# A change to a kernel

A Trainium2 kernel in raw Bass. Each change is traced through the code before it is run; then its result is given, and at the end why.

## The inputs

From the reference program:

~~~python
D_MODEL = 1024
BATCH = 1
SEQ = 512
DEPTH = 1
DEC_BATCH = 1
DEC_SEQ = 32
PAST_LEN = 256
CHUNK = 64
N_META = 16
ROPE_THETA = 500000.0
EPS = 1e-6
QBLOCK = 128
A_HEADS = 8
A_NOPE = 64
A_ROPE = 32
A_V = 64
A_QRANK = 256
A_KVRANK = 128
A_SCALE = (A_NOPE + A_ROPE) ** -0.5
B_HEADS = 8
B_HEAD_DIM = 64
B_ROT = B_HEAD_DIM // 4
B_SCALE = B_HEAD_DIM ** -0.5
IDX_HEADS = 8
IDX_DIM = 64
IDX_ROT = IDX_DIM // 4
IDX_TOPK = 256
IDX_W_SCALE = (IDX_HEADS * IDX_DIM) ** -0.5
PEER_HEADS = 8
PEER_DKEY = 128
N_KEYS = 128
N_EXPERTS = N_KEYS * N_KEYS
PEER_TOPK = 16
PEER_BLOCK = 256
IN_SPLITS = (A_QRANK, A_KVRANK, A_ROPE, B_HEADS * B_HEAD_DIM, B_HEAD_DIM, B_HEAD_DIM,
             IDX_HEADS * IDX_DIM, IDX_HEADS, IDX_DIM, D_MODEL, D_MODEL)
IN_COLS = A_QRANK + A_KVRANK + A_ROPE + B_HEADS * B_HEAD_DIM + 2 * B_HEAD_DIM + IDX_HEADS * IDX_DIM + IDX_HEADS + IDX_DIM + 2 * D_MODEL
kernel_name = 'hybrid_mla_dsa_peer_stream_step'
~~~

The reference program's inputs, by name, type and shape:

~~~text
x_prompt: float32 [1, 512, 1024]
x_sample: float32 [1, 32, 1024]
cache_a_latent: float32 [1, 1, 256, 128]
cache_a_kpe: float32 [1, 1, 256, 32]
cache_b_k: float32 [1, 1, 256, 64]
cache_b_v: float32 [1, 1, 256, 64]
cache_b_idx_k: float32 [1, 1, 256, 64]
meta_tokens: float32 [16, 1024]
ln1_g: float32 [1, 1024]
w_in: float32 [1, 1024, 3688]
a_q_norm_g: float32 [1, 256]
a_kv_norm_g: float32 [1, 128]
a_w_uq: float32 [1, 256, 768]
a_w_ukv: float32 [1, 128, 1024]
a_qk_g: float32 [1, 2, 96]
b_qk_g: float32 [1, 2, 64]
w_o_a: float32 [1, 512, 1024]
w_o_b: float32 [1, 512, 1024]
w_out: float32 [1, 1024, 1024]
ln2_g: float32 [1, 1024]
peer_wq: float32 [1, 1024, 1024]
peer_subkeys: float32 [1, 8, 2, 128, 64]
peer_u: float32 [1, 16384, 1024]
peer_v: float32 [1, 16384, 1024]
~~~

## The kernel

This version passes the check below. Parts that the changes do not touch are left out, as marked.

~~~python
import numpy as np
import concourse.bass as bass
from concourse import mybir
F32 = mybir.dt.float32
F32R = mybir.dt.float32r
BF16 = mybir.dt.bfloat16
U32 = mybir.dt.uint32
ALU = mybir.AluOpType
ACT = mybir.ActivationFunctionType
AX_X = mybir.AxisListType.X
P = 128
D = 1024
DC = D // P
SEQ, DEC, META, PAST = 512, 32, 16, 256
TOK = SEQ + DEC + META
NQ = SEQ + DEC
NT = 5
# ... lines 18 to 43 left out
assert PJ * 4 == COLS and PJ <= 512
NKEY = 128
PH = 8
TOPE = 16
SLOTS = PH * TOPE
HALF = NQ // 2
# ... lines 50 to 69 left out
class Plan:
    def __init__(self, nc, at):
        self.nc, self.at = nc, at
    def __call__(self, name, shape, dt=F32):
        size = int(np.prod(shape[1:])) * (2 if dt == BF16 else 4)
        size = (size + 31) // 32 * 32
        t = self.nc.alloc_sbuf_tensor_at(name, shape, dt, offset=self.at)
        self.at += size
        return t
# ... lines 79 to 90 left out
def project(nc, io, m, sem):
    pl = Plan(nc, m.temps)
# ... lines 93 to 114 left out
    assert pl.at <= m.end
    ident = m.ident
    psum = lambda name, shape: nc.psum_tensor(name, shape, F32)
    with psum("ps_x", [P, DC, P]) as ps_x, psum("ps_pj", [P, 2, 512]) as ps_pj, \
# ... lines 119 to 124 left out
        s_step = sem("a_step")
# ... lines 126 to 147 left out
        s_out = [sem("a_out0"), sem("a_out1")]
# ... lines 149 to 153 left out
        index = {g: n for n, g in enumerate(groups)}
# ... lines 155 to 158 left out
        before = {6: 5, 0: 6, 1: 0, 2: 1, 3: 2, 4: 3}
# ... lines 160 to 162 left out
        def _(sp):
# ... lines 164 to 181 left out
            for t in range(NT):
# ... lines 183 to 187 left out
                for dst, c0, n in ((0, C_KV, KVRANK), (1, C_KPE, ROPE), (2, C_B + 2 * HD * H, HD),
                                   (3, C_BV, HD), (4, C_B + 2 * HD * H + HD, HD)):
                    if t < 4:
                        sp.dma_start(io.new_p[dst][META + P * t:META + P * (t + 1), :],
                                     buf[:, c0:c0 + n]).then_inc(s_out[t % 2], 16)
                    else:
                        sp.dma_start(io.new_s[dst][:, :], buf[0:DEC, c0:c0 + n]).then_inc(s_out[0], 16)
                        sp.dma_start(io.new_p[dst][0:META, :],
                                     buf[DEC:DEC + META, c0:c0 + n]).then_inc(s_out[0], 16)
            sp.wait_ge(s_out[0], 16 * 5 * 4)
            sp.wait_ge(s_out[1], 16 * 5 * 2)
# ... lines 199 to 205 left out
        def _(act):
# ... lines 207 to 213 left out
            def proj_out(t, quarters):
                r = rows_of(t)
                for c in quarters:
                    act.wait_ge(s_proj, 4 * t + c + 1)
                    if c == 0 and t >= 2:
                        act.wait_ge(s_out[t % 2], 16 * 5 * (t // 2))
                        act.wait_ge(s_tr, index[(t - 2, "pair", 2)] + 1)
                    nc.scalar.copy(pr[t % 2][0:r, PJ * c:PJ * (c + 1)],
                                   ps_pj[0:r, c % 2, 0:PJ]).then_inc(s_pr, 1)
            def tr_out(key):
                t, kind, g = key
                n = index[key]
# ... lines 226 to 251 left out
            def mm_out(t, kind):
                r = rows_of(t) if t < NT else P
                for j in range(2):
                    act.wait_ge(s_mm, mm_index[(t, kind, j)] + 1)
                    if kind == "q":
                        if j == 0 and t:
                            act.wait_ge(s_tr, index[(t - 1, "q", 1)] + 1)
# ... lines 259 to 261 left out
                    else:
                        if j == 0 and t in before:
                            act.wait_ge(s_tr, index[(before[t], "k", 1)] + 1)
# ... lines 265 to 269 left out
            def root_rows(t):
                lo = 0 if t < NT else 16
                root(s_ms_q, s_rt_q, turn_of[t] + 1, stq[:, 2, lo:24], stq[:, 1, lo:24])
# ... lines 273 to 303 left out
        def _(dve):
            step = Chain(dve)
            v = nc.vector
            for j, (n, lo, hi) in enumerate(((QRANK, 0, 1), (KVRANK, 1, 2), (ROPE, 2, 3), (HD, 3, 12))):
                v.memset(inv_n[:, lo:hi], 1.0 / n)
# ... lines 309 to 387 left out
            def qk_norm(t):
# ... lines 389 to 391 left out
                lo = 0 if new else 16
# ... lines 393 to 406 left out
                step(v.reciprocal(stq[:, 2, lo:24], stq[:, 2, lo:24]), s_step)
# ... lines 408 to 437 left out
        def _(pe):
# ... lines 439 to 458 left out
            def turn(key):
                t, kind, g = key
                n = index[key]
# ... lines 462 to 503 left out
            for t in range(NT):
                turn((t, "lat", 0))
                pe.wait_ge(s_trc, index[(t, "lat", 0)] + 1)
# ... lines 507 to 518 left out
def attend(nc, io, m, sem):
    pl = Plan(nc, m.temps)
    m.oab = pl("oab", [P, NT, 2, H * AV])
    m.sg = pl("sg", [P, 2, DC, NQ])
    m.after_attend = pl.at
    wg = [pl(f"wg{i}", [P, DC, P]) for i in range(2)]
    vm = pl("vm", [META, H * AV + HD])
    biasA = pl("biasA", [P, KPROMPT])
    biasB = pl("biasB", [P, KPROMPT])
    score = pl("score", [P, KPROMPT])
    rel = [pl(f"rel{i}", [P, KPROMPT]) for i in range(2)]
    logit = [pl(f"logit{i}", [P, KPROMPT]) for i in range(3)]
    prob = [pl(f"prob{i}", [P, KPROMPT]) for i in range(3)]
    probT = [pl(f"probT{i}", [P, NT, P]) for i in range(2)]
    best = pl("best", [P, 8])
    mx = pl("mx", [P, 3, 2])
    total = pl("total", [P, 2, 2, H])
    inv = pl("inv", [P, H])
    assert pl.at <= m.end
    ident = m.ident
    units = [(t, kind, h) for t in range(NT) for kind in ("index", "mla", "dsa") for h in range(H)]
    N = len(units)
    number = {u: n for n, u in enumerate(units)}
    att = [n for n, u in enumerate(units) if u[1] != "index"]
    att_no = {n: i for i, n in enumerate(att)}
    idx_no = {n: i for i, n in enumerate(n for n, u in enumerate(units) if u[1] == "index")}
    TURN, VALUES, LAG = 2, 3, 3
    gates = [(g // 2, g % 2) for g in range(4 * DC)]
    gate_at = {2 * g: g for g in range(len(gates))}
    assert 2 * len(gates) < number[(3, "index", 0)]
    def keys(t):
        return (0, META + P * (t + 1)) if t < 4 else (KPROMPT, PAST + DEC)
    def blocks(t):
        if t < 4:
            return [(META + P * j, P, j) for j in range(t + 1)] + [(0, META, None)]
        return [(0, P, 5), (P, P, 6), (PAST, DEC, 4)]
    def value(kind, h, r, j):
        if kind == "mla":
            return m.va[0:r, j, h, :] if j is not None else vm[0:r, AV * h:AV * (h + 1)]
        return m.vb[0:r, j, :] if j is not None else vm[0:r, H * AV:]
    def halves(buf, t):
        q, nk = queries_of(t), keys(t)[1]
        return buf[0:q, 0:nk].rearrange("p (a k) -> p a k", a=2)
    psum = lambda name, shape: nc.psum_tensor(name, shape, F32)
    with psum("ps_sc", [P, 2, 2, 512]) as ps_sc, psum("ps_pt", [P, 4, P]) as ps_pt, \
            psum("ps_o", [P, 2, 512]) as ps_o, psum("ps_g", [P, 512]) as ps_g, nc.Block() as block:
        s_wg = [sem("b_wg0"), sem("b_wg1")]
        s_gate = sem("b_gate")
        s_gatec = sem("b_gatec")
        s_vm = sem("b_vm")
        s_step = sem("b_step")
# ... lines 570 to 589 left out
        def wait_consumed(eng, n):
            if n in idx_no:
                eng.wait_ge(s_rel, idx_no[n] + 1)
            else:
                eng.wait_ge(s_logit, att_no[n] + 1)
        @block.tensor
        def _(pe):
# ... lines 597 to 612 left out
            def turn(n):
                t, kind, h = units[n]
                q, i = queries_of(t), att_no[n]
                pe.wait_ge(s_prob, i + 1)
                if t == 3 and h == 0:
                    pe.wait_ge(s_gatec, len(gates))
# ... lines 619 to 621 left out
            def values(n):
                t, kind, h = units[n]
                q, i = queries_of(t), att_no[n]
# ... lines 625 to 635 left out
            def gate(g):
                i, hf = gates[g]
# ... lines 638 to 641 left out
                for k in range(DC):
                    ins = nc.tensor.matmul(ps_g[:, 0:HALF], wg[i % 2][:, k, :], m.ht[:, k, HALF * hf:HALF * (hf + 1)],
                                           start=(k == 0), stop=(k == DC - 1))
                ins.then_inc(s_gate, 1)
            for n in range(N + VALUES):
                if n < N:
                    scores(n)
                if n - VALUES in att_no:
                    values(n - VALUES)
                if n - TURN in att_no:
                    turn(n - TURN)
                if n in gate_at:
                    gate(gate_at[n])
        @block.scalar
        def _(act):
            def unit(n):
                t, kind, h = units[n]
                q = queries_of(t)
                if kind == "index":
# ... lines 661 to 667 left out
                i, x = att_no[n], 0 if kind == "mla" else 1
                act.wait_ge(s_max, i + 1)
                if i >= 3:
                    act.wait_ge(s_pt, i - 2)
                if h == 0 and t >= 2:
                    act.wait_ge(s_o, 2 * (t - 2) + 1 + x)
                nk = keys(t)[1]
                nc.scalar.activation(prob[i % 3][0:q, 0:nk], logit[i % 3][0:q, 0:nk], ACT.Exp,
                                     bias=mx[0:q, i % 3, 1:2], scale=A_SCALE if x == 0 else B_SCALE,
                                     accum_out=total[0:q, t % 2, x, h:h + 1]).then_inc(s_prob, 1)
            def turned(n):
                t, kind, h = units[n]
                q, i = queries_of(t), att_no[n]
                act.wait_ge(s_pt, i + 1)
                if i >= 2:
                    act.wait_ge(s_pv, i - 1)
                bl = blocks(t)
                full = sum(r == P for _, r, _ in bl)
                nc.scalar.copy(probT[i % 2][:, 0:full, 0:q], ps_pt[:, 0:full, 0:q])
                r = bl[-1][1]
                nc.scalar.copy(probT[i % 2][0:r, full, 0:q], turned_at(full, r, q)).then_inc(s_ptc, 1)
            for n in range(N + TURN):
                if n < N:
                    unit(n)
                if n - TURN in att_no:
                    turned(n - TURN)
                if n - 1 in gate_at:
                    g = gate_at[n - 1]
                    i, hf = gates[g]
                    act.wait_ge(s_gate, g + 1)
                    nc.scalar.copy(m.sg[:, i // DC, i % DC, HALF * hf:HALF * (hf + 1)],
                                   ps_g[:, 0:HALF]).then_inc(s_gatec, 1)
        @block.vector
        def _(dve):
            step = Chain(dve)
            v = nc.vector
            def index_unit(n):
                t, _, h = units[n]
                q, nk = queries_of(t), keys(t)[1]
                i = idx_no[n]
                dve.wait_ge(s_rel, i + 1)
                w = m.iw[0:q, t, h:h + 1]
                if h == 0:
                    step(v.tensor_scalar(score[0:q, 0:nk], rel[i % 2][0:q, 0:nk], w, None, ALU.mult), s_acc)
                else:
                    step(v.scalar_tensor_tensor(out=score[0:q, 0:nk], in0=rel[i % 2][0:q, 0:nk], scalar=w,
                                                in1=score[0:q, 0:nk], op0=ALU.mult, op1=ALU.add), s_acc)
# ... lines 715 to 718 left out
            def choose_some(t, h):
# ... lines 720 to 722 left out
                assert rounds <= 2 * H
# ... lines 724 to 733 left out
            def logits(n):
                t, kind, h = units[n]
                q, nk = queries_of(t), keys(t)[1]
                i = att_no[n]
# ... lines 738 to 751 left out
            def normalise(n):
                t, kind, _ = units[n]
                q, x = queries_of(t), 0 if kind == "mla" else 1
                dve.wait_ge(s_pv, att_no[n] + 1)
# ... lines 756 to 761 left out
            for n in range(N + LAG):
                if n < N:
                    t, kind, h = units[n]
                    if kind == "index":
                        index_unit(n)
                        if h == H - 1:
                            hide_ahead(t)
                    else:
                        logits(n)
                        if kind == "mla":
                            choose_some(t, h)
                            if h == H - 1:
                                hide_unchosen(t)
                k = n - LAG
                if k >= 0 and units[k][1] != "index" and units[k][2] == H - 1:
                    normalise(k)
def merge(nc, io, m, sem):
    lo = Plan(nc, m.keep)
    m.x = lo("x", [P, NT, D])
    m.after_x = lo.at
    m.h2t = lo("h2t", [P, DC, NQ])
    mt = lo("mt", [P, DC, NQ])
    pl = Plan(nc, m.after_attend)
    ot = pl("ot", [P, 2, 4, NQ])
    w_out = pl("w_out", [P, 2, DC, 512])
    assert pl.at <= m.end, pl.at
    wo = Plan(nc, m.low)("wo", [P, 2, 4, 512])
    sg = lo("sgm", [P, 2, 2, HALF])
    part = lo("part", [P, 2, HALF])
    xs = lo("xs2", [P, 2, D])
    st = lo("st2", [P, 4])
    ln2 = lo("ln2", [P, DC])
    assert lo.at <= m.temps
    ident = m.ident
    with nc.psum_tensor("ps_m", [P, 8, 512], F32) as ps, nc.Block() as block:
        s_x = sem("c_x")
        s_wo = [sem("c_wo0"), sem("c_wo1")]
        s_wout = [sem("c_wout0"), sem("c_wout1")]
        s_ln = sem("c_ln")
        s_ot = sem("c_ot")
        s_otc = sem("c_otc")
        s_z = sem("c_z")
        s_sig = sem("c_sig")
        s_mt = sem("c_mt")
        s_y = sem("c_y")
        s_step = sem("c_step")
        s_res = sem("c_res")
        s_ms = sem("c_ms")
        s_rt = sem("c_rt")
        s_xs = sem("c_xs")
        s_hT = sem("c_hT")
        s_h2 = sem("c_h2")
        @block.sync
        def _(sp):
            for x in range(2):
                sp.dma_start(wo[:, x, :, :], io.w_o[0, x, :, :, :]).then_inc(s_wo[0], 16)
            sp.dma_start(m.x[:, 0:4, :], io.x_prompt[:, :].rearrange("(t p) d -> p t d", p=P)).then_inc(s_x, 16)
            sp.dma_start(m.x[0:DEC, 4, :], io.x_sample[:, :]).then_inc(s_x, 16)
            sp.dma_start(ln2[:, :], io.ln2[:, :]).then_inc(s_ln, 16)
            for c in range(2):
                sp.dma_start(w_out[:, c, :, :], io.w_out[c, :, :, :]).then_inc(s_wout[c], 16)
            sp.wait_ge(s_z, 2 * 4)
            for x in range(2):
                sp.dma_start(wo[:, x, :, :], io.w_o[1, x, :, :, :]).then_inc(s_wo[1], 16)
        @block.tensor
        def _(pe):
            for t in range(NT):
                q = queries_of(t)
                for x in range(2):
                    n = 2 * t + x
                    if n >= 8:
                        pe.wait_ge(s_otc, n - 7)
                    for c in range(4):
                        ins = nc.tensor.transpose(ps[:, n % 8, P * c:P * c + q], m.oab[0:q, t, x, P * c:P * (c + 1)],
                                                  ident[0:q, 0:q])
                    ins.then_inc(s_ot, 1)
            pe.wait_ge(s_otc, 2 * NT)
            for n in range(2 * DC):
                j, hf = n // 2, n % 2
                b = 2 * (n % 4)
                if n % 8 == 0:
                    pe.wait_ge(s_wo[n // 8], 32)
                if n >= 4:
                    pe.wait_ge(s_mt, n - 3)
                for x in range(2):
                    for k in range(4):
                        ins = nc.tensor.matmul(ps[:, b + x, 0:HALF], wo[:, x, k, P * (j % 4):P * (j % 4 + 1)],
                                               ot[:, x, k, HALF * hf:HALF * (hf + 1)], start=(k == 0), stop=(k == 3))
                ins.then_inc(s_z, 1)
            pe.wait_ge(s_mt, 2 * DC)
            def out(t):
                q = queries_of(t)
                for c in range(2):
                    if t == 0:
                        pe.wait_ge(s_wout[c], 16)
                    n = 2 * t + c
                    if n >= 4:
                        pe.wait_ge(s_res, n - 3)
                    for k in range(DC):
                        ins = nc.tensor.matmul(ps[0:q, n % 4, :], mt[:, k, P * t:P * t + q], w_out[:, c, k, :],
                                               start=(k == 0), stop=(k == DC - 1))
                    ins.then_inc(s_y, 1)
            def turn(t):
                q = queries_of(t)
                pe.wait_ge(s_xs, t + 1)
                for c in range(DC):
                    n = 2 * t + c // 4
                    if c % 4 == 0 and n >= 4:
                        pe.wait_ge(s_h2, n - 3)
                    ins = nc.tensor.transpose(ps[:, 4 + n % 4, P * (c % 4):P * (c % 4) + q],
# ... lines 872 to 880 left out
        def _(act):
            for n in range(2 * NT):
# ... lines 883 to 885 left out
                nc.scalar.copy(ot[:, x, :, P * t:P * t + q],
                               ps[:, n % 8, :].rearrange("p (c k) -> p c k", c=4)[:, :, 0:q]).then_inc(s_otc, 1)
            for n in range(2 * DC):
                if n >= 2:
                    act.wait_ge(s_mt, n - 1)
                nc.scalar.activation(sg[:, n % 2, :, :], m.sg[:, :, n // 2, HALF * (n % 2):HALF * (n % 2 + 1)],
# ... lines 892 to 896 left out
        def _(dve):
# ... lines 898 to 900 left out
            for n in range(2 * DC):
                j, hf = n // 2, n % 2
                dve.wait_ge(s_sig, n + 1)
                dve.wait_ge(s_z, n + 1)
                step(v.tensor_tensor(part[:, :, :], sg[:, n % 2, :, :], ps[:, 2 * (n % 4):2 * (n % 4) + 2, 0:HALF],
                                     ALU.mult), s_step)
                step(v.tensor_tensor(mt[:, j, HALF * hf:HALF * (hf + 1)], part[:, 0, :], part[:, 1, :], ALU.add),
# ... lines 908 to 910 left out
            def residual(t):
                q = queries_of(t)
                for c in range(2):
                    n = 2 * t + c
                    dve.wait_ge(s_y, n + 1)
                    step(v.tensor_tensor(m.x[0:q, t, 512 * c:512 * (c + 1)], ps[0:q, n % 4, :],
# ... lines 917 to 927 left out
            def gain(t):
                q = queries_of(t)
                for j in range(2):
                    n = 2 * t + j
                    dve.wait_ge(s_hT, n + 1)
                    v.tensor_tensor(m.h2t[:, 4 * j:4 * j + 4, P * t:P * t + q],
                                    ps[:, 4 + n % 4, :].rearrange("p (c k) -> p c k", c=4)[:, :, 0:q],
# ... lines 935 to 941 left out
TB = 32
NB = NQ // TB
GT = 4
GPB = TB // GT
RING = 2
EG = 4
STEPS = NKEY // EG
HB = (NB // 2 + 1, NB // 2)
HT = (HB[0] * TB, HB[1] * TB)
HOFF = (0, HT[0])
BU = 2 * DC
BPT = P // TB
LEAD = 3
SPT = LEAD + BPT
assert 4 * SPT + LEAD + 1 == STEPS
assert NB * TB == NQ and GPB == 2 * EG and BPT % 2 == 0
THREE = ((0, 0), (0, 1), (1, 0))
def queries(nc, io, m, sem):
    m.qh = Plan(nc, m.low)("qh", [P, PH, NQ])
    lo = Plan(nc, m.after_x)
    lo.at += DC * NQ * 4
    m.hs = lo("hs", [P, 2, DC, NQ], F32R)
    m.after_hs = lo.at
    wq = [lo(f"wq{i}", [P, DC, P]) for i in range(3)]
    ahead = Plan(nc, m.end - (EG * DC * P + PH * 2 * NKEY) * 4)
    assert lo.at <= ahead.at, lo.at
    m.keyb_at = ahead.at
    m.keyb = ahead("keyb", [P, PH, 2, NKEY])
    m.raw = ahead("raw", [P, EG, DC, P])
    assert ahead.at <= m.end
    m.s_key = sem("q_key")
    m.s_raw = [sem(f"q_raw{e}") for e in range(EG)]
    with nc.psum_tensor("ps_q", [P, 2, 2, 512], F32) as ps, nc.Block() as block:
        s_wq = [sem(f"q_wq{i}") for i in range(3)]
        s_q = sem("q_q")
        s_zero = sem("q_zero")
        s_qc = sem("q_qc")
        s_high = sem("q_high")
        s_low = sem("q_low")
        @block.sync
        def _(sp):
            for h in range(PH):
                if h >= 3:
                    sp.wait_ge(s_q, h - 2)
                sp.dma_start(wq[h % 3][:, :, :], io.peer_wq[h, :, :, :]).then_inc(s_wq[h % 3], 16)
            for e in range(EG):
                sp.dma_start(m.raw[:, e, :, :], io.peer_u[e]).then_inc(m.s_raw[e], 16)
        @block.gpsimd
        def _(pool):
            nc.gpsimd.memset(m.keyb[:, :, :, :], 0.0).then_inc(s_zero, 1)
            pool.wait_ge(s_zero, 1)
            for a in range(2):
                pool.dma_start(m.keyb[HD * a:HD * (a + 1), :, a, :], io.subkeys[a, :, :, :]).then_inc(m.s_key, 16)
        @block.tensor
        def _(pe):
            for h in range(PH):
                pe.wait_ge(s_wq[h % 3], 16 * (h // 3 + 1))
                if h >= 2:
                    pe.wait_ge(s_qc, h - 1)
                for hf in range(2):
                    for k in range(DC):
                        ins = nc.tensor.matmul(ps[:, h % 2, hf, 0:HALF], wq[h % 3][:, k, :],
                                               m.h2t[:, k, HALF * hf:HALF * (hf + 1)],
# ... lines 1005 to 1007 left out
        def _(act):
            for h in range(PH):
                act.wait_ge(s_q, h + 1)
                nc.scalar.copy(m.qh[:, h, :].rearrange("p (a k) -> p a k", a=2),
                               ps[:, h % 2, :, 0:HALF]).then_inc(s_qc, 1)
# ... lines 1013 to 1019 left out
def retrieve(nc, io, m, sem):
    mid_plan = Plan(nc, m.after_x)
    sc = [mid_plan(f"sc{i}", [P, PH, 2, NKEY]) for i in range(2)]
    work = mid_plan("work", [P, NKEY * 2])
    assert mid_plan.at <= m.after_x + DC * NQ * 4
    pl = Plan(nc, m.after_hs)
    slots = pl("slots", [P, 5, NQ])
    stage = [pl("stage0", [P, NKEY, TB])]
    left = pl("left", [P, RING, GT, 3, NKEY], BF16)
    m.cand_at = pl.at
    cand = pl("cand", [P, PH, TOPE * TOPE])
    hot = cand[:, :, :].rearrange("p h (i j) -> p (h i) j", i=TOPE)
    top = pl("top", [P, PH, TOPE])
    val = pl("val", [P, PH, 2, TOPE])
    ind = pl("ind", [P, PH, 2, TOPE], U32)
    pos = pl("pos", [P, PH, TOPE], U32)
    posb = pl("posb", [P, 2, SLOTS], U32)
    posf = pl("posf", [P, 2, SLOTS])
    indf = pl("indf", [P, PH, 2, TOPE])
# ... lines 1039 to 1041 left out
    ssum = pl("ssum", [P, 2, PH])
    right = pl("right", [P, RING, GT, NKEY], BF16)
    stage.append(pl("stage1", [P, NKEY, TB]))
    number = pl("number", [P, NKEY], BF16)
    us = pl("us", [P, 2, 2, DC, P], F32R)
    gel = pl("gel", [P, EG, NQ])
    assert pl.at <= m.keyb_at, pl.at
    keyb, raw = m.keyb, m.raw
    rawv = nc.alloc_sbuf_tensor_at("rawv", [P, EG, D], F32, offset=m.keyb_at + PH * 2 * NKEY * 4)
    m.rawv = rawv
    m.gelv = Plan(nc, m.after_x)("gelv", [P, 2, EG, NQ])
    m.gt = Plan(nc, m.cand_at)("gt", [P, 2, NB, EG, TB])
    assert NB * EG * TB == NQ * EG <= PH * TOPE * (TOPE + 1)
    m.s_rawv = [sem(f"f_raw{e}") for e in range(EG)]
    m.s_in = [sem("f_in0"), sem("f_in1")]
    ident = m.ident
    first_key, second_key, gate_parts = slots[:, 0, :], slots[:, 1, :], [slots[:, 2 + x, :] for x in range(3)]
    with nc.psum_tensor("ps_r", [P, 8, 512], F32) as ps, nc.Block() as block:
        ps_u, ps_s, ps_k, ps_t = ps[:, 0:2, :], ps[:, 2:4, :], ps[:, 4:6, :], ps[:, 6:8, :]
        s_num = sem("d_num")
        s_s = sem("d_s")
        s_sc = sem("d_sc")
        s_used = sem("d_used")
        s_step = sem("d_step")
        s_shift = sem("d_shift")
        s_exp = sem("d_exp")
        s_pick = sem("d_pick")
        s_turn = sem("d_turn")
        s_slot = sem("d_slot")
# ... lines 1071 to 1083 stand in the diff
                if t == 0:
                    for s in range(LEAD - 1):
                        step(s, None, 0, None)
                else:
                    with eng.Fori(s0, s0 + LEAD - 1) as s:
                        step(s, None, 0, None)
                step(s0 + LEAD - 1, None, 0, t)
                s0 += LEAD
                if t == 0:
                    for j in range(BPT):
                        step(s0 + j, b0 + j, j % 2, None)
                elif t < NT - 1:
                    with eng.Fori(0, BPT // 2) as i:
                        step(i * 2 + s0, i * 2 + b0, 0, None)
                        step(i * 2 + (s0 + 1), i * 2 + (b0 + 1), 1, None)
                else:
                    step(STEPS - 1, NB - 1, 0, None)
                after_blocks(t)
        @block.sync
        def _(sp):
            def load(s, e, dst_only=False):
                src = io.peer_u[s * EG + e] if isinstance(s, int) else io.peer_u[bass.ds(s * EG + e, 1)].squeeze(0)
                sp.dma_start(raw[:, e, :, :], src).then_inc(s_raw[e], 16)
            def store(s, e):
                sp.wait_ge(s_gelu, s * (2 * EG) + 2 * (e + 1))
                dst = io.gelu[s * EG + e] if isinstance(s, int) else io.gelu[bass.ds(s * EG + e, 1)].squeeze(0)
                sp.dma_start(dst, gel[:, e, :]).then_inc(s_kept[e], 16)
            with sp.Fori(0, STEPS - 1) as s:
                for e in range(EG):
# ... lines 1113 to 1137 stand in the diff
            g.iota(num[:, :], [[1, TOPE]], base=0, channel_multiplier=0,
                   allow_small_or_imprecise_dtypes=True).then_inc(s_num, 1)
            g.iota(number[:, :], [[1, NKEY]], base=0, channel_multiplier=0,
                   allow_small_or_imprecise_dtypes=True).then_inc(s_num, 1)
            with pool.Fori(0, STEPS) as s:
                for e in range(EG):
                    pool.wait_ge(s_high, s * EG + (e + 1))
                    g.tensor_tensor(us[:, e % 2, 1, :, :], raw[:, e, :, :], us[:, e % 2, 0, :, :].bitcast(F32),
                                    ALU.subtract).then_inc(s_split, 1)
        @block.tensor
        def _(pe):
            def scores(t):
                q = queries_of(t)
                for g in range(4):
                    n = 4 * t + g
                    if n >= 2:
                        pe.wait_ge(s_sc, n - 1)
                    for i in range(2):
# ... lines 1156 to 1169 left out
            def group(b, k):
                pe.wait_ge(s_hot, b * GPB + (k + 1))
# ... lines 1172 to 1176 left out
            def step(s, b, par, t):
                for e in range(EG):
                    pe.wait_ge(s_split, s * EG + (e + 1))
                    for hf in range(2):
                        if not isinstance(s, int) or EG * s + e:
                            pe.wait_ge(s_gelu, s * (2 * EG) + (2 * e + hf - 1))
                        for k in range(DC):
                            for i, (x, y) in enumerate(THREE):
                                ins = nc.tensor.matmul(ps_u[:, hf, 0:HT[hf]], us[:, e % 2, x, k, :],
                                                       m.hs[:, y, k, HOFF[hf]:HOFF[hf] + HT[hf]],
                                                       start=(k == 0 and i == 0), stop=(k == DC - 1 and i == 2))
                        ins.then_inc(s_u, 1)
                        if b is not None:
                            group(b, 2 * e + hf)
                    if t is not None and e == EG - 2:
                        turn(t)
# ... lines 1193 to 1197 left out
        def _(act):
# ... lines 1199 to 1216 left out
            def high(s, e):
                act.wait_ge(s_raw[e], s * 16 + 16)
                if not isinstance(s, int) or EG * s + e >= 2:
                    act.wait_ge(s_u, s * (2 * EG) + 2 * (e - 1))
                nc.scalar.copy(us[:, e % 2, 0, :, :], raw[:, e, :, :]).then_inc(s_high, 1)
            def step(s, b, par, t):
                for e in range(EG):
                    if e < EG - 1:
                        high(s, e + 1)
                    elif not isinstance(s, int) or s < STEPS - 1:
                        high(s + 1, 0)
                    if not isinstance(s, int) or s:
                        act.wait_ge(s_kept[e], s * 16)
                    if b is not None and e == 0 and (not isinstance(b, int) or b >= 2):
                        act.wait_ge(s_store[par], (b - par) * 8)
                    for hf in range(2):
                        act.wait_ge(s_u, s * (2 * EG) + (2 * e + hf + 1))
                        nc.scalar.activation(gel[:, e, HOFF[hf]:HOFF[hf] + HT[hf]], ps_u[:, hf, 0:HT[hf]],
                                             ACT.Gelu_apprx_tanh).then_inc(s_gelu, 1)
                        if b is not None:
                            k = 2 * e + hf
                            act.wait_ge(s_prod, b * GPB + (k + 1))
                            nc.scalar.copy(stage[par][:, :, GT * k:GT * (k + 1)],
                                           ps_s[:, k % 2, :].rearrange("p (t i) -> p i t", t=GT)
                                           ).then_inc(s_out, 1)
                    if t is not None and e == 0:
                        exponentials(t)
                    if t is not None and e == EG - 2:
                        slot(t)
                if b is not None:
                    act.wait_ge(s_out, b * GPB + GPB)
                    dst = io.dense[b] if isinstance(b, int) else io.dense[bass.ds(b, 1)].squeeze(0)
                    act.dma_start(dst, stage[par][:, :, :]).then_inc(s_store[par], 16)
# ... lines 1250 to 1254 left out
        def _(dve):
# ... lines 1256 to 1263 left out
            def choose(t):
                q = queries_of(t)
                dve.wait_ge(s_sc, 4 * t + 4)
                for h in range(PH):
# ... lines 1268 to 1272 left out
                step(v.tensor_tensor(c4, val[0:q, :, 0, :].unsqueeze(3).to_broadcast([q, PH, TOPE, TOPE]),
                                     val[0:q, :, 1, :].unsqueeze(2).to_broadcast([q, PH, TOPE, TOPE]), ALU.add),
                     s_step)
                for h in range(PH):
# ... lines 1277 to 1289 left out
                hot4 = hot[0:q].rearrange("p (h i) j -> p h i j", h=PH)
                for a in range(2):
                    step(v.tensor_tensor(hot[0:q], last(posf[0:q, a, :], TOPE), mid(num[0:q, :], SLOTS),
                                         ALU.is_equal), s_step)
                    step(v.tensor_tensor(hot4, hot4, indf[0:q, :, a, :].unsqueeze(2).to_broadcast([q, PH, TOPE, TOPE]),
# ... lines 1295 to 1299 left out
                step(v.tensor_tensor(out[0:q, 2, :].rearrange("p (h k) -> p h k", h=PH), top[0:q],
# ... lines 1301 to 1309 left out
            def one_hots(b):
                for k in range(GPB):
                    if not isinstance(b, int) or GPB * b + k >= RING:
                        dve.wait_ge(s_out, b * GPB + (k - RING + 1))
                    for j in range(GT):
                        tok = bass.ds(b * TB + (GT * k + j), 1)
                        for x in range(3):
                            ins = v.tensor_scalar(left[:, k % RING, j, x, :], number[:, :], first_key[:, tok],
                                                  gate_parts[x][:, tok], ALU.is_equal, ALU.mult)
                    keys = second_key[:, bass.ds(b * TB + GT * k, GT)]
                    v.tensor_tensor(right[:, k % RING, :, :], mid(number[:, :], GT), last(keys, NKEY),
                                    ALU.is_equal).then_inc(s_hot, 1)
            dve.wait_ge(s_num, 2)
            for t in range(NT):
                choose(t)
                dve.wait_ge(s_slot, t + 1)
                gate_in_parts(t)
                if t == 0:
# ... lines 1328 to 1333 stand in the diff
    vs = lo("vs", [P, 2, EG, 2, D], F32R)
    assert lo.at <= m.cand_at
    pl = Plan(nc, m.cand_at + 2 * EG * NQ * 4)
    ws = pl("ws", [P, 2, EG, 2, NQ], F32R)
    wf = pl("wf", [P, 2, NQ])
    assert pl.at <= m.keyb_at
    raw, gt, gel = m.rawv, m.gt, m.gelv
    with nc.psum_tensor("ps_b", [P, 8, 512], F32) as ps, nc.Block() as block:
        s_raw, s_in = m.s_rawv, m.s_in
        s_high = sem("f_high")
        s_split = sem("f_split")
        s_full = sem("f_full")
        s_whigh = sem("f_whigh")
        s_w = sem("f_w")
        s_b = sem("f_b")
        s_add = sem("f_add")
        def pairs(eng, body):
            body(0, 0)
            body(1, 1)
            with eng.Fori(0, STEPS // 2 - 1) as i:
                body(i * 2 + 2, 0)
                body(i * 2 + 3, 1)
        @block.sync
        def _(sp):
            def gates(s, par):
                sp.dma_start(gt[:, par, :, :, :].rearrange("p b e t -> p b (e t)"),
                             io.dense[:, :, bass.ds(s * EG, EG), :].rearrange("b p e t -> p b (e t)")
# ... lines 1361 to 1368 stand in the diff
                    src = io.peer_v[:, s * EG + e, :] if isinstance(s, int) else \
                        io.peer_v[:, bass.ds(s * EG + e, 1), :].squeeze(1)
                    sp.dma_start(raw[:, e, :], src).then_inc(s_raw[e], 16)
                if not isinstance(s, int):
                    sp.wait_ge(s_w, s * EG - EG)
                    gates(s, par)
                    sp.dma_start(gel[:, par, :, :], io.gelu[bass.ds(s * EG, EG), :, :].rearrange("e p n -> p e n")
                                 ).then_inc(s_in[par], 16)
            pairs(sp, load)
        @block.gpsimd
        def _(pool):
            def split(s, par):
                for e in range(EG):
                    pool.wait_ge(s_high, s * EG + (e + 1))
                    nc.gpsimd.tensor_tensor(vs[:, par, e, 1, :], raw[:, e, :], vs[:, par, e, 0, :].bitcast(F32),
                                            ALU.subtract).then_inc(s_split, 1)
            pairs(pool, split)
        @block.scalar
        def _(act):
            def high(s, par):
                if not isinstance(s, int):
                    act.wait_ge(s_b, s * BU - BU)
                for e in range(EG):
                    act.wait_ge(s_raw[e], s * 16 + 16)
                    nc.scalar.copy(vs[:, par, e, 0, :], raw[:, e, :]).then_inc(s_high, 1)
            pairs(act, high)
        @block.tensor
        def _(pe):
            def products(s, par):
# ... lines 1398 to 1404 stand in the diff
                            pe.wait_ge(s_w, s * EG + (e + 1))
                        for i, (x, y) in enumerate(THREE):
                            ins = nc.tensor.matmul(ps[:, n % 8, 0:HT[hf]], vs[:, par, e, x, P * c:P * (c + 1)],
                                                   ws[:, par, e, y, cols], start=(e == 0 and i == 0),
                                                   stop=(e == EG - 1 and i == 2))
                    ins.then_inc(s_b, 1)
            pairs(pe, products)
# ... lines 1412 to 1421 stand in the diff
                    v.tensor_tensor(wf[:, e % 2, :].rearrange("p (b t) -> p b t", t=TB),
                                    gel[:, par, e, :].rearrange("p (b t) -> p b t", t=TB),
                                    gt[:, par, :, e, :], ALU.mult).then_inc(s_full, 1)
                    dve.wait_ge(s_full, s * EG + (e + 1))
                    v.tensor_copy(ws[:, par, e, 0, :], wf[:, e % 2, :]).then_inc(s_whigh, 1)
                    dve.wait_ge(s_whigh, s * EG + (e + 1))
                    v.tensor_tensor(ws[:, par, e, 1, :], wf[:, e % 2, :], ws[:, par, e, 0, :].bitcast(F32),
                                    ALU.subtract).then_inc(s_w, 1)
            def add(s):
                for n in range(BU):
                    c, hf = n // 2, n % 2
                    cols = slice(HOFF[hf], HOFF[hf] + HT[hf])
                    dve.wait_ge(s_b, s * BU + (n + 1))
# ... lines 1435 to 1440 stand in the diff
                weights(i * 2 + 2, 0)
                add(i * 2 + 1)
                weights(i * 2 + 3, 1)
                add(i * 2 + 2)
            add(STEPS - 1)
def finish(nc, io, m, sem):
    with nc.psum_tensor("ps_f", [P, 8, 512], F32) as ps, nc.Block() as block:
        s_t = sem("g_t")
        s_y = sem("g_y")
        s_out = sem("g_out")
        @block.tensor
        def _(pe):
            for n in range(2 * NT):
                t, j = n // 2, n % 2
                q = queries_of(t)
                if n >= 8:
                    pe.wait_ge(s_y, n - 7)
                for c in range(4):
                    ins = nc.tensor.transpose(ps[0:q, n % 8, P * c:P * (c + 1)],
                                              m.acc[:, 4 * j + c, P * t:P * t + q], m.ident[:, :])
                ins.then_inc(s_t, 1)
        @block.vector
        def _(dve):
            for n in range(2 * NT):
# ... lines 1465 to 1467 left out
                nc.vector.tensor_tensor(m.x[0:q, t, 512 * j:512 * (j + 1)], ps[0:q, n % 8, :],
                                        m.x[0:q, t, 512 * j:512 * (j + 1)], ALU.add).then_inc(s_y, 1)
        @block.sync
        def _(sp):
            for t in range(NT):
                sp.wait_ge(s_y, 2 * t + 2)
                dst = io.y_prompt[P * t:P * (t + 1), :] if t < 4 else io.y_sample[:, :]
                sp.dma_start(dst, m.x[0:queries_of(t), t, :]).then_inc(s_out, 16)
            sp.wait_ge(s_out, 16 * NT)
class Names:
    pass
def hybrid_step(nc, io):
    m = Names()
    m.end = 229344
    pl = Plan(nc, BASE)
    m.ident = pl("ident", [P, P])
    m.low = pl.at
    m.ht = pl("ht", [P, DC, TOK])
    m.keep = pl.at
    m.kt = pl("kt", [P, H, KEYS])
    m.qt = pl("qt", [P, H, NQ])
    m.biq = pl("biq", [P, H, NQ])
# ... lines 1490 to 1493 left out
    m.temps = pl.at
    sem = nc.alloc_semaphore
# ... lines 1496 to 1514 left out
def lay_out(x):
# ... lines 1516 to 1523 left out
    w_o = np.stack([rows(a["w_o_a"][0]), rows(a["w_o_b"][0])])
# ... lines 1525 to 1527 left out
    return {
# ... lines 1529 to 1538 left out
        "w_o": w_o.reshape(2, P, 4, 2, 512).transpose(3, 0, 1, 2, 4),
        "w_out": rows(a["w_out"][0]).reshape(P, DC, 2, 512).transpose(2, 0, 1, 3),
        "peer_wq": a["peer_wq"][0].reshape(DC, P, PH, P).transpose(2, 1, 0, 3),
        "subkeys": a["peer_subkeys"][0].transpose(1, 3, 0, 2),
        "peer_u": a["peer_u"][0].reshape(NKEY, NKEY, DC, P).transpose(1, 3, 2, 0),
        "peer_v": a["peer_v"][0].reshape(NKEY, NKEY, D),
# ... lines 1545 to 1548 left out
def kernel(**inputs):
# ... lines 1550 to 1552 left out
    io = Names()
# ... lines 1554 to 1558 left out
        io.__dict__[name] = t
# ... lines 1560 to 1562 left out
    io.y_prompt, io.y_sample = outs["y_prompt"], outs["y_sample"]
    io.new_p = [outs[f"new_p_{i}"] for i in range(5)]
    io.new_s = [outs[f"new_s_{i}"] for i in range(5)]
    io.dense = nc.dram_tensor("dense_gates", (NB, P, NKEY, TB), F32, kind="Internal").ap()
    io.gelu = nc.dram_tensor("gelu", (NKEY, P, NQ), F32, kind="Internal").ap()
# ... lines 1568 to 1571 left out
~~~

## The check

Each version is built for the chip and then run in the instruction-level simulator with its race detector on. The run must end, and the outputs must be finite and agree with the reference within bounds. A version can fail by a data race, a semaphore race, a deadlock, NaN or inf, wrong values, a read of memory that it has not written, or a refusal by the build. The simulator fills memory that was never written with NaN and refuses most reads of bytes that still belong to an earlier tile.

## Change 1, to the kernel above

~~~diff
--- before.py
+++ after.py
@@ -1071,13 +1071,13 @@
         s_hot = sem("d_hot")
         s_prod = sem("d_prod")
         s_out = sem("d_out")
-        s_store = [sem("d_store0"), sem("d_store1")]
+        s_store = m.s_store = [sem("d_store0"), sem("d_store1")]
         s_raw = m.s_raw
         s_high = sem("d_high")
         s_split = sem("d_split")
         s_u = sem("d_u")
         s_gelu = sem("d_gelu")
-        s_kept = [sem(f"d_kept{e}") for e in range(EG)]
+        s_kept = m.s_kept = [sem(f"d_kept{e}") for e in range(EG)]
         def schedule(eng, step, after_blocks):
             for t in range(NT):
                 s0, b0 = SPT * t, BPT * t
@@ -1113,25 +1113,21 @@
                     sp.wait_ge(s_split, s * EG + (e + 1))
                     load(s + 1, e)
                     store(s, e)
-            for e in range(EG):
-                sp.wait_ge(s_split, EG * (STEPS - 1) + e + 1)
-                sp.dma_start(rawv[:, e, :], io.peer_v[:, e, :]).then_inc(m.s_rawv[e], 16)
             sp.wait_ge(s_pick, NT)
             for e in range(EG):
                 sp.wait_ge(s_kept[e], 16 * 2)
-            for s in range(2):
-                sp.dma_start(m.gelv[:, s, :, :], io.gelu[EG * s:EG * (s + 1), :, :].rearrange("e p n -> p e n")
-                             ).then_inc(m.s_in[s], 16)
             sp.wait_ge(s_store[0], 16 * (NB // 2))
             sp.wait_ge(s_store[1], 16 * (NB // 2))
             sp.dma_start(m.gt[:, 0, 0:NB - 1, :, :].rearrange("p b e t -> p b (e t)"),
                          io.dense[0:NB - 1, :, 0:EG, :].rearrange("b p e t -> p b (e t)")).then_inc(m.s_in[0], 16)
+            for s in range(2):
+                sp.dma_start(m.gelv[:, s, :, :], io.gelu[EG * s:EG * (s + 1), :, :].rearrange("e p n -> p e n")
+                             ).then_inc(m.s_in[s], 16)
+            for e in range(EG):
+                sp.wait_ge(s_split, EG * (STEPS - 1) + e + 1)
+                sp.dma_start(rawv[:, e, :], io.peer_v[:, e, :]).then_inc(m.s_rawv[e], 16)
             for e in range(EG):
                 store(STEPS - 1, e)
-            for e in range(EG):
-                sp.wait_ge(s_kept[e], 16 * STEPS)
-            sp.wait_ge(s_store[0], 16 * (NB // 2 + 1))
-            sp.wait_ge(s_store[1], 16 * (NB // 2))
         @block.gpsimd
         def _(pool):
             g = nc.gpsimd
@@ -1328,6 +1324,8 @@
                     one_hots(0)
                 with dve.Fori(max(BPT * t, 1), min(BPT * (t + 1), NB)) as b:
                     one_hots(b)
+            dve.wait_ge(s_out, NB * GPB)
+            step(v.tensor_copy(m.gt[:, 0, NB - 1, :, :], stage[(NB - 1) % 2][:, 0:EG, :]), s_step)
 def experts(nc, io, m, sem):
     m.acc = Plan(nc, m.low)("acc", [P, DC, NQ])
     lo = Plan(nc, m.after_x + 2 * EG * NQ * 4)
@@ -1361,8 +1359,11 @@
                              ).then_inc(s_in[par], 16)
             def load(s, par):
                 if isinstance(s, int) and s == 0:
-                    sp.dma_start(gt[:, 0, NB - 1, :, :], io.dense[NB - 1, :, 0:EG, :]).then_inc(s_in[0], 16)
+                    for par in range(2):
+                        sp.wait_ge(m.s_store[par], 16 * (NB // 2 + 1 - par))
                     gates(1, 1)
+                    for e in range(EG):
+                        sp.wait_ge(m.s_kept[e], 16 * STEPS)
                     return
                 for e in range(EG):
                     sp.wait_ge(s_split, s * EG + (e + 1 - EG))
@@ -1398,7 +1399,8 @@
                 for n in range(BU):
                     c, hf = n // 2, n % 2
                     cols = slice(HOFF[hf], HOFF[hf] + HT[hf])
-                    pe.wait_ge(s_add, s * BU + (n - 7 + 1) if not isinstance(s, int) or BU * s + n >= 8 else 1)
+                    if not isinstance(s, int) or BU * s + n >= 8:
+                        pe.wait_ge(s_add, s * BU + (n - 7 + 1))
                     for e in range(EG):
                         if n == 0:
                             pe.wait_ge(s_split, s * EG + (e + 1))
@@ -1412,10 +1414,8 @@
         @block.vector
         def _(dve):
             v = nc.vector
-            v.memset(m.acc[:, :, :], 0.0).then_inc(s_add, 1)
-            dve.wait_ge(s_add, 1)
             def weights(s, par):
-                dve.wait_ge(s_in[par], (s - par) * 16 + (32 if par else 48))
+                dve.wait_ge(s_in[par], (s - par) * 16 + 32)
                 if not isinstance(s, int) or s >= 2:
                     dve.wait_ge(s_b, s * BU - BU)
                 for e in range(EG):
@@ -1435,6 +1435,8 @@
                     v.tensor_tensor(m.acc[:, c, cols], ps[:, n % 8, 0:HT[hf]], m.acc[:, c, cols],
                                     ALU.add).then_inc(s_add, 1)
             weights(0, 0)
+            v.memset(m.acc[:, :, :], 0.0).then_inc(s_add, 1)
+            dve.wait_ge(s_add, 1)
             weights(1, 1)
             add(0)
             with dve.Fori(0, STEPS // 2 - 1) as i:
~~~

### Trace

1. The hunks.
 - H1: `s_store` and `s_kept` are also kept on `m`.
 - H2: the sync tail of `retrieve` is reordered: gt blocks 0..15, both `gelv` loads, `rawv` loads, then `store(STEPS-1, e)`. The final waits on `s_kept` (512) and on `s_store` (144 and 128) are removed.
 - H3: vector waits `s_out` for 136 and copies `stage[0][:, 0:4, :]` to `m.gt[:, 0, 16, :, :]`.
 - H4: the DMA of gt block 16 in `load(0)` goes. The waits for `s_store` and `s_kept` appear around `gates(1, 1)`.
 - H5: PE waits on `s_add` only from product 8 on.
 - H6: `weights` waits 32 for both parities. The memset of `acc` moves behind `weights(0, 0)`.

2. H1. The names are set while `retrieve` is traced and read in `experts`, which is traced later, as its uses of `m.s_rawv` and `m.s_in` show. These are plain handles, and nothing printed clears them. Nothing fails here.

3. H2, the counts of the early loads. `s_kept[e] >= 32` means that stores 0 and 1 of gelu have landed. ACT waits `s_kept[e], s*16` before it rewrites `gel`, so one store per slot is in flight. `gelv` lies on `sc` and `work`: 2*4*544*4 = 17408 bytes, exactly DC*NQ*4, and `s_pick >= NT` precedes it as before. Dense blocks 0..15 are 8 stores per stage. Store 9 of stage 0 is issued only after ACT saw `s_store[0] >= 128`, so 128 cannot be reached by a mixture.

4. H2, is there a deadlock from moving `rawv`? Inside `retrieve` nobody waits for `s_rawv`. The `s_split` values 125..128 depend on raw loads issued by the Fori (`load(s + 1, e)` up to 31). ACT at step 31 waits `s_kept[e] >= 496`, which is stores 0..30, all issued in the Fori. Sync blocks nobody on the way, so there is no cycle.

5. H3, the operand and region. `stage[(17-1)%2]` is stage 0, and `step(STEPS - 1, NB - 1, 0, None)` writes `stage[0]`. Shapes [P,4,32] and [P,4,32] agree, and dense[b] is a copy of stage, so `0:EG` picks keys 0..3 as the removed DMA did. gt block 16 starts at float 16*128 = 2048 after `cand`, hence is exactly `top` (128 floats). The DMA of blocks 0..15 ends at float 2048, so the two are disjoint. `top` was last read on vector in `gate_in_parts`, after `s_slot`. Its omitted lines are not judged.

6. H3, the wait. GPB is 8 and NB is 17: 136 copies of ACT, each incrementing `s_out` once. The last needs `s_hot` 136, already issued by vector. Both the ACT-issued DMA and the vector copy read stage 0, which is harmless. `step` waits for its own write, judging by its other uses, so the bytes exist before the block ends. The wait closes this one.

7. H4 and H6, input counts. `s_in[0]` gets 16 from gt and 16 from gelv[0]: 32. `s_in[1]` gets 16 from gelv[1] and 16 from `gates(1,1)`: 32. Step 2 adds 32: the wait is 2*16+32 = 64. Step 3: 2*16+32 = 64. Step 31: 30*16+32 = 512, against 32*16 delivered. All agree. Step 2's loads come after `s_w >= 4`, past the wait for 32, so no later increment can meet it.

8. H4, DRAM order. `gates(1,1)` reads all 17 blocks of dense; the loop waits 16*9 = 144 and 16*8 = 128 first. Gelu of steps 2..31 is read after `s_kept >= 512`. The rebinding of `par` is harmless, since literals are passed and `return` follows. DRAM data is ordered.

9. Now the SBUF side of the removed waits. At the end of `retrieve` two kinds of DMA that the removed waits covered may be in flight: ACT's `dma_start(dst, stage[0])` for block 16, and sync's four stores of `gel`. A block end orders the engines, as the passing code relies on; but the Trainium skill's page on DMA says that only the full completion count shows that a DMA is finished. Question: which experts buffers lie on stage 0 and `gel`, and who orders their first write?

10. Stage 0. From `after_x`: vs starts at 17408 and is 65536 long, to 82944. hs ends at 52224, slots at 63104, stage0 at 79488, left at 85632 = `cand_at`. vs parity 0 ends at 50176, before stage0. Parity 1 (50176..82944) covers it. Its first writer is `high(1, 1)`, after `s_raw[e] >= 32`. That count needs `load(1, 1)`, which sync issues after `s_store[0] >= 144` in `load(0, 0)`. The chain holds, so stage 0 is safe.

11. `gel`. From `cand_at`: cand 8192, top 512, val 1024, ind 1024, pos 512, posb 1024, posf 1024, indf 1024 make 14336. Then comes U for the left-out lines, ssum 64, right 2048 (16448+U), stage1 16384 (32832+U), number 256 (33088+U), us 16384 (49472+U). So gel spans 49472+U to 58176+U. In experts, `pl` starts at +17408: ws 34816 long, to 52224, then wf 4352 long, 52224..56576. The ranges wf and gel meet for any U below 7104. The left-out three lines hold at least `num` (64 bytes) and `pick`, which `choose` calls `out` (three rows of 128 floats or so, 1536 bytes); with such sizes gel starts near 51 to 53 KB in decimal bytes, and wf lies across it. U itself is not printed, so this rests on those modest tables.

12. Who orders the first write of wf behind the stores? `weights(0, 0)` on vector waits only `dve.wait_ge(s_in[par], ... + 32)`. Those 32 come from the gt and gelv[0] DMAs, issued BEFORE `store(STEPS - 1, e)`. The next condition, on `s_b`, is skipped for s = 0. Then `v.tensor_tensor(wf[:, 0, :] ...)` writes 52224..54400 at once. Sync does wait for `m.s_kept[e] >= 512`, but in `load(0, 0)`, on its own queue, and vector's step 0 receives nothing from it. Before the change, the wait for `16 * STEPS` stood before the block end and ordered this pair. Now the DMA that reads `gel` of step 31 and vector's write of wf are unordered. About 2 µs of DMA fixed cost lies against an immediate vector instruction, so even the timing favours an overlap.

13. Could `s_in[0]` be completed late enough to imply the stores? No: DMAs on one queue are not ordered in completion, and these are earlier ones anyway. ws parity 0 (17408..34816) lies on right and stage1, whose stores were waited to 128 in `retrieve`; that part is clean.

14. H5. Products 0..7 use banks 0..7 fresh after the block end. For n = 8 the wait is 2: memset plus add 0, which has read bank 0. This holds.

15. H6, memset. `acc` lies at `m.low` over qh, finished. `dve.wait_ge(s_add, 1)` stands before `add(0)`, and only the memset has incremented by then. PE does not touch acc. This holds too.

16. Weighing. Counts, DRAM order, the gt copy and stage 0 all close. What remains is the WAR pair: the final `gel` stores against `wf` in `weights(0, 0)`. The detector would meet it at the start of experts on every schedule, before any value comparison. The forecast is a data race, with the unprinted U as the main doubt.

Verdict before the run: it fails with a data race (chance of passing: 14 in 100).

### Result

The version failed with a data race.

~~~text
RaceCondition: Single-core race (core 0)
WRITE(wf_18479) without proper synchronization with prior op READ(gel_5442) that updates d_kept0 to 512, but this WRITE only waited on d_kept0 >= 496. The prior op is SDMA packets on HWDGE queue of SP (qSPDynamicHW) engines 0,1,2,3,4,5,6,7,8,9,10,11,12,13,14,15 (#342 on engine 0).
Prior Instruction I-5553 :  SP DMACopy wait:S[d_gelu]>=250 out=[dt.float32@gelu_set+8634368:[[544, 128], [1, 544]]] in=[dt.float32@gel_5442_set:[[2176, 128], [1, 544]]] queue=qSPDynamicHW mode=Copy oob_is_err=True cce_op=AluOpType.bypass single_packet=False ant_dge_precooked=True  update:S[d_kept0]+=16
Current Instruction I-19699 : DVE TensorTensor wait:S[f_in0]>=32 out=[dt.float32@wf_18479_set:[[1088, 128], [1, 544]]] in=[dt.float32@gelv_5444_set:[[4352, 128], [1, 544]], dt.float32@gt_5445_set:[[4352, 128], [128, 17], [1, 32]]] op=AluOpType.mult  update:S[f_full]++1
~~~

## Trying a fix

Step 12 found this: `wf_18479` is written after only `f_in0` >= 32, while store 31 of `gel_5442`, which raises `d_kept0` to 512, may still be reading. Vector needs all four `m.s_kept` counts at 512 before `weights(0, 0)`; the wait on sync alone cannot order it.

~~~diff
--- before.py
+++ after.py
@@ -1435,4 +1435,6 @@
                     v.tensor_tensor(m.acc[:, c, cols], ps[:, n % 8, 0:HT[hf]], m.acc[:, c, cols],
                                     ALU.add).then_inc(s_add, 1)
+            for e in range(EG):
+                dve.wait_ge(m.s_kept[e], 16 * STEPS)
             weights(0, 0)
             v.memset(m.acc[:, :, :], 0.0).then_inc(s_add, 1)
~~~

Each `s_kept[e]` receives 32 stores of 16, exactly 512, and all are issued before sync leaves `retrieve`, so no cycle arises. Every later write of `wf` and of `ws` follows these waits on vector. Stage 0 stays covered through `load(1, 1)` and `s_raw`, stage 1 through `s_in[0]`. The remaining risk is a second fault, for instance around the copy over `top`, whose last readers are partly in left-out lines. Chance of passing: 87 in 100.

The patched version passed the check.

The run confirms that with vector's waits for 512 the reported pair is ordered and no second fault shows; the patched version was not run on a chip. The patch cures the fault and gives up the overlap of `weights(0, 0)` with the last stores. "Vector needs all four" is too wide: slot 3 of `gel` starts at 56000+U, past the end of `wf` at 56576, since U is above 576. The doubt about `top` was a guess at left-out lines.

## Why change 1 failed

The deciding rule is the Trainium skill's page on DMA: only the full semaphore count shows that a DMA has finished. A block end orders the engines, not a sync DMA, like these stores, that nobody waited for. The wait for `16 * STEPS` at the end of `retrieve`, followed by the block end, protected this pair before the change. On a chip the store could carry `wf` values into `io.gelu` for step 31; this was not run, and it depends on timing.

The trace in hindsight. The forecast of a data race was right. Step 12 decided it and holds: sync's wait in `load(0, 0)` gives vector nothing.

Step 11 rested on the unprinted U, and step 13's "lies on right and stage1" shares that doubt. The message closes step 11's: slot 0 of `gel` (49472+U..51648+U) meets the first `wf` write, 52224..54400, only for U above 576 and below 4928. Step 5 named `gate_in_parts` as the place of the last read of `top`, but no printed line shows that: the last printed read of `top` is the one that fills `out[0:q, 2, :]`. The stage 0 store, cleared in step 10, was not named by the message, and the patched version passed with no further wait for it. The trace named no second fault, and the run showed none.

To carry over. When a wait for a DMA's completion moves from the end of one block into one engine's queue in the next, list every engine that overwrites the DMA's source or uses its destination, and check that each one's wait chain, directly or through another engine, covers the completion of this DMA, not just counts of DMAs issued earlier.
